# A change to a kernel

A Trainium2 kernel in raw Bass. Each change is traced through the code before it is run; then its result is given, and at the end why.

## The inputs

From the reference program:

~~~python
D_MODEL = 1024
BATCH = 1
SEQ = 512
DEPTH = 2
DEC_BATCH = 8
DEC_SEQ = 16
PAST_LEN = 256
CHUNK = 64
Q_BLOCK = 128
N_A = DEPTH // 2
N_B = DEPTH - N_A
SB_HEADS = 16
SB_HEAD_DIM = D_MODEL // SB_HEADS
SB_WIDTH = SB_HEADS * SB_HEAD_DIM
DA_HEADS = 8
DA_HEAD_DIM = D_MODEL // (2 * DA_HEADS)
DA_V_DIM = 2 * DA_HEAD_DIM
DA_WIDTH = DA_HEADS * DA_V_DIM
DA_QK_WIDTH = DA_HEADS * 2 * DA_HEAD_DIM
ROT_DIM = DA_HEAD_DIM // 4
ROPE_THETA = 500000.0
NORM_EPS = 1e-6
MASK_VALUE = -1e30
kernel_name = "yoco_stickbreak_diffattn_stream_step"
_drawn_inputs = setup_inputs
def setup_inputs(seed: int = 0) -> dict:
    key = jax.random.key(seed)
    ks = jax.random.split(key, 32)
    f32 = jnp.float32
    D = D_MODEL
    sd = D ** -0.5
    def nrm(k, shape, s=1.0):
        return jax.random.normal(k, shape, f32) * s
    def gain(k, shape):
        return 1.0 + 0.05 * jax.random.normal(k, shape, f32)
    return {
        "x_prompt": nrm(ks[0], (BATCH, SEQ, D)),
        "x_sample": nrm(ks[1], (DEC_BATCH, DEC_SEQ, D)),
        "c_prompt": nrm(ks[2], (BATCH, D)),
        "c_sample": nrm(ks[3], (DEC_BATCH, D)),
        "cache_a_k": nrm(ks[4], (N_A, DEC_BATCH, PAST_LEN, SB_HEADS, SB_HEAD_DIM)),
        "cache_a_v": nrm(ks[5], (N_A, DEC_BATCH, PAST_LEN, SB_HEADS, SB_HEAD_DIM)),
        "cache_b_k": nrm(ks[6], (DEC_BATCH, PAST_LEN, DA_HEADS, 2, DA_HEAD_DIM)),
        "cache_b_v": nrm(ks[7], (DEC_BATCH, PAST_LEN, DA_HEADS, DA_V_DIM)),
        "ln_pre_a": gain(ks[8], (N_A, D)),
        "ln_post_a": gain(ks[9], (N_A, D)),
        "mod_w_a": nrm(ks[10], (N_A, D, 3 * D), sd),
        "mod_b_a": nrm(ks[11], (N_A, 3 * D), 0.02),
        "w_in_a": nrm(ks[12], (N_A, D, 4 * SB_WIDTH), sd),
        "w_out_a": nrm(ks[13], (N_A, SB_WIDTH, D), SB_WIDTH ** -0.5),
        "ln_kv": gain(ks[14], (D,)),
        "mod_w_kv": nrm(ks[15], (D, 2 * D), sd),
        "mod_b_kv": nrm(ks[16], (2 * D,), 0.02),
        "w_kv_b": nrm(ks[17], (D, DA_QK_WIDTH + DA_WIDTH), sd),
        "ln_pre_b": gain(ks[18], (N_B, D)),
        "ln_post_b": gain(ks[19], (N_B, D)),
        "mod_w_b": nrm(ks[20], (N_B, D, 3 * D), sd),
        "mod_b_b": nrm(ks[21], (N_B, 3 * D), 0.02),
        "w_in_b": nrm(ks[22], (N_B, D, DA_QK_WIDTH + DA_WIDTH), sd),
        "w_out_b": nrm(ks[23], (N_B, DA_WIDTH, D), DA_WIDTH ** -0.5),
        "lambda_q1": nrm(ks[24], (N_B, DA_HEAD_DIM), 0.1),
        "lambda_k1": nrm(ks[25], (N_B, DA_HEAD_DIM), 0.1),
        "lambda_q2": nrm(ks[26], (N_B, DA_HEAD_DIM), 0.1),
        "lambda_k2": nrm(ks[27], (N_B, DA_HEAD_DIM), 0.1),
        "subln_b": gain(ks[28], (N_B, DA_V_DIM)),
    }
def setup_inputs(seed=0):
    import zlib
    import numpy as np
    out = dict(_drawn_inputs(seed))
    spreads = {}
    factors = {'mod_b_kv': 2.701, 'lambda_q1': 5.746, 'lambda_k1': 8.0}
    for name, (base, spread) in spreads.items():
        noise = np.random.default_rng([zlib.crc32(name.encode()), seed]).standard_normal(out[name].shape)
        drawn = base * np.exp(spread * noise) if base else spread * noise
        out[name] = __import__('jax').numpy.asarray(drawn.astype(out[name].dtype))
    for name, factor in factors.items():
        out[name] = (out[name] * factor).astype(out[name].dtype)
    return out
~~~

## The kernel

This version passes the check below. Parts that the changes do not touch are left out, as marked.

~~~python
import math
from contextlib import ExitStack
import numpy as np
import concourse.bass as bass
from concourse import mybir
from concourse.alu_op_type import AluOpType as ALU
F32 = mybir.dt.float32
BF16 = mybir.dt.bfloat16
F32R = mybir.dt.float32r
ACT = mybir.ActivationFunctionType
AX = mybir.AxisListType
P = 128
D = 1024
KT = D // P
SEQ = 512
NT = SEQ // P
NSEQ = 8
NEW = 16
TT = NT + 1
TOK = TT * P
PAST = 256
PK = PAST // P
KEYS = PAST + NEW
PAIRS = 8
HD = 64
NC = 512
# ... lines 27 to 33 left out
HEAD = 8
# ... lines 35 to 65 left out
def build(nc, i, o):
    ctx = ExitStack()
    with ctx:
        def sb(name, shape, dt=F32):
            return ctx.enter_context(nc.sbuf_tensor(name, shape, dt))
        def sem(name):
            return ctx.enter_context(nc.semaphore(name))
# ... lines 73 to 78 left out
        X, RA, RB, RC, RD, KN = (region(20) for _ in range(6))
        WR, RH = region(16), region(5)
# ... lines 81 to 84 left out
        def sub(r, a, n):
            return r[:, int(a * KB):int(a * KB) + n]
        def cut(r, a, /, **dims):
            names = " ".join(dims)
            return sub(r, a, math.prod(dims.values())).rearrange(f"p ({names}) -> p {names}", **dims)
# ... lines 90 to 95 left out
        G = [sb(f"gate_{l}", [P, 2, D]) for l in "ab"]
# ... lines 97 to 109 left out
        yvar = sb("yvar", [P, 3, TT])
# ... lines 111 to 116 left out
        gvec = [[sub(X, 8 * l + 4 * b, D) for b in range(2)] for l in range(2)]
        def msum(pos):
            return sub(RH, 3, NC) if pos % 2 == 0 else sub(RC, 16, NC) if pos < 4 else sub(X, 16, NC)
        xh, h32a = tok(KN), feat(RB)
        kT, qT, gT, v, knat, qnat = feat(RA), feat(RB), feat(RC), tok(RD), tok(KN), tok(RC)
        xh2, hkv32, hb32 = tok(RC), feat(RD), feat(RB)
        kbT, qbT, vb, kbn, qbn, obuf = feat(RA), feat(RB), tok(RD), tok(KN), tok(X), tok(X)
        ysb = tok(KN)
        junk = [sub(RH, 2 * b, NC) for b in range(2)]
        qz = cut(WR, 8, b=2, h=2, n=NC)
        AT = cut(KN, 0, h=2, j=NT, q=NC)
        vst = cut(KN, 16, b=2, j=NT, n=P)
        beta, stay, ex = cut(X, 0, b=4, n=NC), cut(X, 8, b=4, n=NC), cut(X, 16, b=2, n=NC)
        pr, wT = cut(KN, 0, b=2, c=2, n=NC), cut(KN, 8, b=2, n=NC)
        kc = [cut(KN, 8 * b, k=PK, n=D) for b in range(2)]
        vc = [cut(RD, 8 * b, k=PK, n=D) for b in range(2)]
        vnew = [sub(KN, 16, D), sub(RD, 16, D)]
        ktc = [cut(X, 8.5 * b, k=PAIRS, n=KEYS) for b in range(2)]
        qb = cut(X, 17, k=PAIRS, n=32)
# ... lines 136 to 142 stand in the diff
        swT = cut(KN, 18, k=3, n=WTW)
        gate0 = G[0][:, :, :].rearrange("p a n -> p (a n)")
        spr, cmat, osb = cut(gate0, 0, g=2, n=KEYS), cut(gate0, 3, g=2, n=P), cut(gate0, 4, b=2, n=2 * P)
        sq = cut(gate0, 0, b=2, n=D)
        ps = [ctx.enter_context(nc.psum_tensor(f"bank{b}", [P, NC], F32)) for b in range(8)]
        caches = {
# ... lines 149 to 151 left out
            "bv": i["cache_b_v"].rearrange("s (k p) h d -> s p k (h d)", p=P),
        }
        out_p = {
# ... lines 155 to 158 left out
            "bv": o["bv_p"].rearrange("b (t p) h d -> p (b t) (h d)", p=P),
# ... lines 160 to 168 left out
        bv_rows = o["bv_s"].rearrange("s q h d -> s q (h d)")
        o_scratch, x_scratch = i["o_scratch"], i["x_scratch"]
# ... lines 171 to 179 left out
        A0, YA, B0, YB = 0, 6, 8, 14
        dst_of = {"ak": knat, "av": v, "aq": qnat, "bk": kbn, "bv": vb, "bq": qbn}
        freed, count = {}, {"act": 0, "dve": 0}
        for ci, (kind, _, _) in enumerate(chunks):
# ... lines 184 to 198 left out
        s_const, s_mask, s_x, s_c, s_vec = sem("const_in"), sem("mask_in"), sem("x_in"), sem("c_in"), sem("vectors_in")
        s_maskb, s_silu_c, s_cz, s_lam, s_lamx, s_sub = (sem(n) for n in (
            "masks_cast", "silu_c", "c_zeroed", "lambda_dots", "lambda_exp", "subln_scaled"))
        s_gb, s_first = sem("gate_vectors_in"), [sem(f"first_in{n}") for n in range(4)]
        s_w, s_mw = [sem(f"weights_in{b}") for b in range(2)], [sem(f"mod_weights_in{b}") for b in range(2)]
        s_whi, s_wlo, s_wu = sem("w_high"), sem("w_low"), sem("w_slot_used")
        s_mu, s_macc, s_msum, s_mout, s_mdone = (sem(n) for n in (
            "mod_slot_used", "mod_first_summed", "mod_partial_read", "mod_out", "mod_read"))
        s_dve = sem("dve_chain")
        s_ss, s_var, s_sqrt, s_xh = sem("squares_summed"), sem("variance"), sem("sqrt_done"), sem("normed_ready")
        s_tr, s_trA, s_trV = sem("transposed"), sem("transposed_read_act"), sem("transposed_read_dve")
        s_pj, s_pjA, s_pjV = sem("projected"), sem("projected_read_act"), sem("projected_read_dve")
# ... lines 211 to 218 stand in the diff
        s_ghi, s_glo, s_g, s_gr = ([sem(f"g_{n}_{l}") for l in "ab"] for n in ("w_high", "w_low", "projected", "read"))
        a_qz, a_vst, a_z, a_sig, a_ex, a_mul, a_t, a_at, a_av, a_or = (sem("a_" + n) for n in (
            "q_staged", "v_staged", "z_ready", "sigmoids", "scanned", "a_ready", "t_ready", "at_ready", "o_ready", "o_read"))
        c_kt, c_krA, c_krV, c_q, c_z, c_sig, c_ex, c_mul, c_t, c_at, c_av, c_or = (sem("c_" + n) for n in (
            "k_transposed", "k_read_act", "k_read_dve", "q_staged", "z_ready", "sigmoids", "scanned",
            "a_ready", "t_ready", "at_ready", "o_ready", "o_read"))
        c_k, c_v, c_vn = ([sem(f"c_{n}_in{b}") for b in range(2)] for n in ("k", "v", "vnew"))
# ... lines 226 to 236 stand in the diff
            ci, s = divmod(n, SL)
            if s == SL - 1:
                eng.wait_ge(s_pj, TT * (ci + 1))
            else:
                eng.wait_ge(s_wu, (SL - 1) * ci + s + 1)
        def wait_read(eng, ci, t):
            for e, v_ in freed[ci, t]:
                eng.wait_ge({"act": s_pjA, "dve": s_pjV}[e], v_)
# ... lines 245 to 248 left out
        GROUPS = [("s", 0), ("s", 1)] + [("p", k) for k in range(KT)]
        tr_of, uses = {}, []
        for st in STAGES:
            tr_of[st] = []
            for g, (kind, k) in enumerate(GROUPS):
                affine = st in ("xa", "xb")
                engines = ["dve"] if (affine and kind == "s") or st == "og" else ["act", "dve"] if st == "xb" \
# ... lines 256 to 268 left out
        def tr_dst(dst, g):
            kind, k = GROUPS[g]
# ... lines 271 to 290 left out
        def _(sp):
            sp.dma_start(cin, i["cT"]).then_inc(s_c, 16)
            sp.dma_start(const[:, :], i["consts"]).then_inc(s_const, 16)
            sp.dma_start(first[0], i["mod_w_a"][0].rearrange("(k p) n -> p k n", p=P)[:, :, 0:NC]).then_inc(s_first[0], 16)
# ... lines 295 to 313 left out
            for l, (bias, ln) in enumerate(((i["mod_b_a"], i["ln_post_a"]), (i["mod_b_b"], i["ln_post_b"]))):
                sp.dma_start(gvec[l][0], bias[0, 2 * D:3 * D].partition_broadcast(P)).then_inc(s_gb, 16)
# ... lines 316 to 343 left out
            with sp.Fori(0, NSEQ // 2) as it:
                for b in range(2):
                    s = it * 2 + b
                    sp.wait_ge(c_kt, s * 4 + (HEAD - 4))
                    sp.dma_start(kc[b], caches["ak"][s]).then_inc(c_k[b], 16)
                    sp.wait_ge(c_av, s * 2 + (HEAD - 2))
                    sp.dma_start(vc[b], caches["av"][s]).then_inc(c_v[b], 16)
                    sp.dma_start(vnew[b][0:NEW, :], av_rows[s]).then_inc(c_vn[b], 16)
            sp.wait_ge(c_z, HEAD + 2 * NSEQ)
            sp.dma_start(x[:, 0:NT, :], i["x_prompt"].rearrange("b (t p) n -> p (b t) n", p=P)).then_inc(s_xr, 16)
            sp.dma_start(x[:, NT, :], i["x_sample"].rearrange("s q n -> (s q) n")).then_inc(s_xr, 16)
            for n in range(SL * YA + 2, SL * B0 + 2):
                load(n)
            for t in range(TT):
                sp.wait_ge(s_x2, t + 1)
                sp.dma_start(x_scratch[:, t, :], x[:, t, :]).then_inc(s_xs, 16)
            for n in range(SL * B0 + 2, SL * YB):
                load(n)
            gates(1, SL * YB)
            sp.wait_ge(s_glo[1], HEAD + PAIRS)
            load(SL * YB)
            load(SL * YB + 1)
            sp.wait_ge(b_or, HEAD + NT * PAIRS)
            sp.wait_ge(s_stored["bv"], 32)
            with sp.Fori(0, NSEQ // 2) as it:
                for b in range(2):
# ... lines 370 to 379 stand in the diff
            sp.dma_start(x[:, :, :], x_scratch).then_inc(s_xr, 16)
            for n in range(SL * YB + 2, SL * len(chunks)):
                load(n)
            for t in range(TT):
                sp.wait_ge(s_x2, TT + t + 1)
                sp.dma_start(out_p["y"][:, t, :] if t < NT else out_s["y"], x[:, t, :]).then_inc(s_out, 16)
            sp.wait_ge(s_out, 16 * TT)
# ... lines 387 to 393 stand in the diff
                zeros[0] += 1
                nc.gpsimd.memset(a, 0.0).then_inc(s_zero, 1)
                pool.wait_ge(s_zero, zeros[0])
            def store(name, src, ci):
# ... lines 398 to 400 left out
            def stage_q(p, b, src, done, scores, per):
                pool.wait_ge(scores, p * per + (HEAD - per))
                for h in range(2):
                    rows = slice(HD * h, HD * (h + 1))
                    nc.gpsimd.tensor_copy(qz[rows, b, h, :], src[rows, p, 0:SEQ]).then_inc(done, 1)
                    pool.wait_ge(done, p * 2 + (HEAD + h + 1))
            def stage_new(s, b, kt_src, q_src, kt_dst, q_dst, done, z_done):
                pool.wait_ge(z_done, s * 2 + HEAD)
                new = bass.ds(s * NEW + SEQ, NEW)
                copies = [(kt_dst[b][:, :, PAST:KEYS], kt_src[:, :, new]), (q_dst[0:HD, :, 0:NEW], q_src[0:HD, :, new]),
                          (q_dst[HD:P, :, NEW:32], q_src[HD:P, :, new])]
                for n, (dst, src) in enumerate(copies):
                    nc.gpsimd.tensor_copy(dst, src).then_inc(done, 1)
                    pool.wait_ge(done, s * 3 + (HEAD + n + 1))
# ... lines 415 to 423 left out
            with pool.Fori(0, PAIRS // 2) as it:
                for b in range(2):
# ... lines 426 to 428 left out
                    nc.gpsimd.tensor_copy(vst[:, b], v[:, 0:NT, bass.ts(p, P)]).then_inc(a_vst, 1)
                    pool.wait_ge(a_vst, p + (HEAD + 1))
            pool.wait_ge(a_or, HEAD + PAIRS)
            zero(qb)
            with pool.Fori(0, NSEQ // 2) as it:
                for b in range(2):
                    stage_new(it * 2 + b, b, kT, qT, ktc, qb, c_q, c_z)
            pool.wait_ge(s_rot, 1)
            store("bk", kbn, 9)
            store("bv", vb, 11)
# ... lines 439 to 443 left out
                zero(qz[0:HD, b, 1, :])
            with pool.Fori(0, PAIRS // 2) as it:
                for b in range(2):
                    stage_q(it * 2 + b, b, qbT, b_qz, b_s, NT)
# ... lines 448 to 471 stand in the diff
            nc.scalar.activation(cT[:, :, 0:ROWS], cin, ACT.Silu).then_inc(s_silu_c, 1)
            act.wait_ge(s_lam, 1)
            nc.scalar.activation(small[:, 2:4], small[:, 0:2], ACT.Exp).then_inc(s_lamx, 1)
            def square_sums(stage, dst, ready):
                for t in range(TT):
                    ready(t)
                    nc.scalar.activation(dst[:, t, :], x[:, t, :], ACT.Square,
# ... lines 479 to 492 left out
            def read(ci):
                kind, c = chunks[ci][0], chunks[ci][2]
                for t in range(TT):
                    for e, v_ in freed[ci, t]:
# ... lines 497 to 499 left out
                        if kind[0] == "y":
                            act.wait_ge(s_pjA, v_ - 1)
# ... lines 502 to 515 left out
            def read_transposes(stage, dst):
                for g, (n, es) in enumerate(tr_of[stage]):
                    if "act" in es:
                        act.wait_ge(s_tr, n + 1)
                        nc.scalar.activation(tr_dst(dst, g), tr_bank(n, g), ACT.Copy).then_inc(s_trA, 1)
# ... lines 521 to 537 left out
            def g_high(l, p, b):
                act.wait_ge(s_gw[l][b], (p - b) * 8 + 16)
                act.wait_ge(s_g[l], p * 2 + (HEAD - 2))
                nc.scalar.activation(whl[:, b, 0, :], wraw[b], ACT.Copy).then_inc(s_ghi[l], 1)
            def read_g(l, p, half):
                act.wait_ge(s_g[l], p * 2 + (HEAD + half + 1))
                nc.scalar.activation(gT[:, p, 320 * half:320 * (half + 1)], ps[7][:, 0:320], ACT.Copy).then_inc(s_gr[l], 1)
# ... lines 545 to 547 left out
            def sig(p, u):
# ... lines 549 to 552 left out
                nc.scalar.activation(stay[:, u % 4, 0:w], ps[u % 4][:, 0:w], ACT.Sigmoid, scale=-SCALE).then_inc(a_sig, 1)
            def read_at(p, u):
# ... lines 555 to 558 left out
                nc.scalar.activation(AT[:, h, 0:q + 1, P * q:P * (q + 1)],
                                     ps[4 + u % 2][:, 0:P * (q + 1)].rearrange("p (j n) -> p j n", j=q + 1),
                                     ACT.Copy).then_inc(a_at, 1)
# ... lines 562 to 586 left out
            def sig_s(s):
                for g in range(2):
# ... lines 589 to 591 left out
                    nc.scalar.activation(sstay[:, g, :], ps[2 + g][:, 0:KEYS], ACT.Sigmoid, scale=-SCALE).then_inc(c_sig, 1)
            def sample_a(s, b, more):
                if more:
                    read_k(ktc, c_kt, c_krA, s + 1, 1 - b)
                for g in range(2):
# ... lines 597 to 599 left out
                    nc.scalar.activation(sAT[0:NEW, g, 2, :], ps[4 + g][0:NEW, 2 * P:3 * P], ACT.Copy).then_inc(c_at, 1)
# ... lines 601 to 611 left out
            act.wait_ge(s_gr[0], HEAD + 2 * PAIRS)
# ... lines 613 to 618 left out
            def y_root(layer):
                act.wait_ge(s_yv, layer + 1)
                nc.scalar.activation(yvar[:, 2, :], yvar[:, 1, :], ACT.Sqrt).then_inc(s_ysr, 1)
            y_root(0)
            square_sums(1, xh2, lambda t: act.wait_ge(s_x2, t + 1))
# ... lines 624 to 630 left out
            act.wait_ge(s_xs, 16 * TT)
            stream(B0, YB)
            read_transposes("kb", kbT)
            read_transposes("qb", qbT)
            act.wait_ge(s_stored["bk"], 32)
            wait_stage_read(act, "qb")
            def exps(p, u):
                w = P * (NT - u)
                act.wait_ge(b_nb, p * NT + (HEAD + u + 1))
                act.wait_ge(b_t, p * NT + (HEAD + u - 1))
                for c in range(2):
                    nc.scalar.activation(pr[:, u % 2, c, 0:w], ps[2 * (u % 2) + c][:, 0:w], ACT.Exp,
                                         bias=small[:, 16 + 4 * u + c:17 + 4 * u + c], scale=SCALE,
                                         accum_out=small[:, 32 + 4 * u + c:33 + 4 * u + c]).then_inc(b_p, 1)
            def read_wt(p, u):
                w = P * (NT - u)
                act.wait_ge(b_t, p * NT + (HEAD + u + 1))
                act.wait_ge(b_o, p * NT + (HEAD + u - 1))
                nc.scalar.activation(wT[:, u % 2, 0:w], ps[4 + u % 2][:, 0:w], ACT.Copy).then_inc(b_wt, 1)
            def read_o(p, u):
                act.wait_ge(b_o, p * NT + (HEAD + u + 1))
# ... lines 652 to 678 stand in the diff
            pair_b(PAIRS - 2, 0, True)
            pair_b(PAIRS - 1, 1, False)
            def exps_s(s):
                for g in range(2):
                    act.wait_ge(d_nb, s * 2 + (HEAD + g + 1))
                    act.wait_ge(d_wt, s + HEAD)
                    nc.scalar.activation(spr[:, g, :], ps[2 + g][:, 0:KEYS], ACT.Exp, bias=small[:, 18 + g:19 + g],
                                         scale=SCALE, accum_out=small[:, 20 + g:21 + g]).then_inc(d_p, 1)
            def sample_b(s, b, more):
                if more:
                    read_k(ktcb, d_kt, d_krA, s + 1, 1 - b)
                act.wait_ge(d_wt, s + (HEAD + 1))
                act.wait_ge(d_o, s + HEAD)
                nc.scalar.activation(swT[:, 0:2, 0:P], ps[4][:, 0:2 * P].rearrange("p (k n) -> p k n", k=2), ACT.Copy)
                nc.scalar.activation(swT[0:NEW, 2, 0:P], ps[4][0:NEW, 2 * P:3 * P], ACT.Copy).then_inc(d_wtr, 1)
# ... lines 694 to 701 stand in the diff
            exps_s(0)
            with act.Fori(0, NSEQ // 2 - 1) as it:
                for b in range(2):
                    sample_b(it * 2 + b, b, True)
            sample_b(NSEQ - 2, 0, True)
# ... lines 707 to 713 stand in the diff
                    act.wait_ge(s_oin, 16)
                if t >= 2:
                    act.wait_ge(s_oss, t - 1)
                nc.scalar.activation(sq[:, t % 2, :], obuf[:, t, :], ACT.Square).then_inc(s_osq, 1)
# ... lines 718 to 723 left out
            stream(YB, len(chunks))
            y_root(1)
        @block.vector
        def _(dve):
# ... lines 728 to 732 left out
            for s in (a_ex, a_mul, a_or, c_ex, c_mul, c_or, c_krV, b_mx, b_nb, b_rc, b_c1, b_w, d_mx, d_nb, d_rc, d_rs,
                      d_cm, d_krV, *s_glo):
                dve.sem_inc(s, HEAD)
            nc.vector.memset(cT[:, :, ROWS:32], 0.0).then_inc(s_cz, 1)
            def norm(stage, dst):
                a, b = TT * stage, TT * (stage + 1)
                dve.wait_ge(s_ss, b)
                nc.vector.tensor_scalar(ss[:, a:b], ss[:, a:b], 1.0 / D, EPS, ALU.mult, ALU.add).then_inc(s_var, 1)
# ... lines 741 to 753 left out
            def finish_task(n):
# ... lines 755 to 757 left out
                if c < 4:
                    vi = {"a": 0, "kv": 2, "b": 4}[group] + c // 2
                    k = slice(4 * (c % 2), 4 * (c % 2) + 4)
                    dst = modT[:, vi, k, :]
                    bias = biasT[:, vi, k].unsqueeze(2).to_broadcast([P, 4, ROWS])
                    src = ps[7][:, 0:4 * ROWS].rearrange("p (k r) -> p k r", k=4)
                    if vi % 2 == 0:
                        nc.vector.tensor_tensor(dst, src, bias, ALU.add).then_inc(s_mdone, 1)
                    else:
# ... lines 767 to 769 left out
                        nc.vector.tensor_tensor(dst, dst, ln, ALU.mult).then_inc(s_mdone, 1)
                else:
                    layer = 0 if group == "a" else 1
                    half = slice(NC * (c - 4), NC * (c - 3))
                    dve.wait_ge(s_gb, 64)
                    dst = G[layer][:, r, half]
                    link(nc.vector.tensor_tensor(dst, ps[7][:, :], gvec[layer][0][:, half], ALU.add))
                    nc.vector.tensor_tensor(dst, dst, gvec[layer][1][:, half], ALU.mult).then_inc(s_mdone, 1)
# ... lines 778 to 787 left out
            def read(ci):
                kind, c = chunks[ci][0], chunks[ci][2]
                for t in range(TT):
                    for e, v_ in freed[ci, t]:
                        if e != "dve":
                            continue
                        dve.wait_ge(s_pj, TT * ci + t + 1)
                        if kind[0] == "y":
                            dst = ysb[:, t, NC * c:NC * (c + 1)]
# ... lines 797 to 803 stand in the diff
                    if n + 1 < SL * c1:
                        w_low(n + 1)
                    todo = tasks_of(ci - 1) if ci < YA else []
                    if s < len(todo):
# ... lines 808 to 816 left out
                    if n == SL * 10 - 1:
                        wait_chunk_read(dve, 9)
                        rotate(kbn, WR[:, 8 * KB:16 * KB])
            dve.wait_ge(s_vec, 64)
            link(nc.vector.tensor_tensor(lamv[:, 0:3:2, :], lamv[:, 0:3:2, :], lamv[:, 1:4:2, :], ALU.mult))
            nc.vector.tensor_reduce(small[:, 0:2], lamv[:, 0:3:2, :], AX.X, ALU.add).then_inc(s_lam, 1)
# ... lines 823 to 857 left out
            def read_transposes(stage, dst):
                for g, (n, es) in enumerate(tr_of[stage]):
                    if "dve" in es:
                        dve.wait_ge(s_tr, n + 1)
                        nc.vector.tensor_copy(tr_dst(dst, g), tr_bank(n, g)).then_inc(s_trV, 1)
            def rotate(a, tmp):
# ... lines 864 to 874 left out
                nc.vector.tensor_tensor(x2, tm[2], tm[0], ALU.add).then_inc(s_rot, 1)
# ... lines 876 to 881 left out
            def g_low(l, p, b):
                dve.wait_ge(s_ghi[l], p + (HEAD + 1))
                nc.vector.tensor_tensor(whl[:, b, 1, :], wraw[b], whl[:, b, 0, :].bitcast(F32), ALU.subtract)\
                    .then_inc(s_glo[l], 1)
            def scan(p, u):
                w = P * (UNITS[u][1] + 1)
                dve.wait_ge(a_sig, p * 8 + (HEAD + u + 1))
# ... lines 889 to 892 left out
            def mul(p, u):
# ... lines 894 to 896 left out
                nc.vector.tensor_tensor(b, b, ex[:, u % 2, 0:w - 1], ALU.mult).then_inc(a_mul, 1)
            def pair_a(p, b, more):
# ... lines 899 to 910 left out
                nc.vector.tensor_copy(qT[:, p, 0:SEQ], ps[6][:, :]).then_inc(a_or, 1)
# ... lines 912 to 931 left out
            def scans_s(s):
                for g in range(2):
                    dve.wait_ge(c_sig, s * 2 + (HEAD + g + 1))
# ... lines 935 to 938 left out
                for g in range(2):
                    dve.wait_ge(c_ex, s * 2 + (HEAD + g + 1))
                    bt = sbeta[:, g, 0:KEYS - 1]
                    nc.vector.tensor_tensor(bt, bt, sex[:, g, 0:KEYS - 1], ALU.mult).then_inc(c_mul, 1)
# ... lines 943 to 962 left out
            for k in range(KT):
                dve.wait_ge(s_gact, k + 1)
                nc.vector.tensor_tensor(qT[:, k, :], qT[:, k, :], gT[:, k, :], ALU.mult).then_inc(s_gate, 1)
# ... lines 966 to 969 left out
            def residual(layer):
                dve.wait_ge(s_pjA, freed[(YA, YB)[layer] + 1, TT - 1][0][1])
                link(nc.vector.tensor_tensor(yvar[:, 0, :], ysq[:, 0, :], ysq[:, 1, :], ALU.add))
                nc.vector.tensor_scalar(yvar[:, 1, :], yvar[:, 0, :], 1.0 / D, EPS, ALU.mult, ALU.add).then_inc(s_yv, 1)
                dve.wait_ge(s_ysr, layer + 1)
                link(nc.vector.reciprocal(yvar[:, 0, :], yvar[:, 2, :]))
# ... lines 976 to 988 stand in the diff
            for g, (n, es) in enumerate(tr_of["xb"]):
                dve.wait_ge(s_tr, n + 1)
                if GROUPS[g][0] == "p":
                    dve.wait_ge(s_trA, tr_done(n, "act"))
# ... lines 993 to 998 left out
            dve.wait_ge(s_xs, 16 * TT)
            stream(B0, YB)
            wait_chunk_read(dve, 13)
            rotate(qbn, WR[:, 8 * KB:16 * KB])
            read_transposes("kb", kbT)
            read_transposes("qb", qbT)
            dve.wait_ge(s_stored["bk"], 32)
            def maxes(p, u):
                w = P * (NT - u)
                mx, nb = small[:, 12:14], small[:, 16 + 4 * u:18 + 4 * u]
                dve.wait_ge(b_s, p * NT + (HEAD + u + 1))
                dve.wait_ge(b_nb, p * NT + (HEAD + u))
                for c in range(2):
                    ins = nc.vector.tensor_reduce(small[:, 12 + c:13 + c], ps[2 * (u % 2) + c][:, 0:w], AX.X, ALU.max)
                ins.then_inc(b_mx, 1)
                dve.wait_ge(b_mx, p * NT + (HEAD + u + 1))
                nc.vector.tensor_scalar(nb, mx, -SCALE, None, ALU.mult).then_inc(b_nb, 1)
            def combine(p, u):
                w = P * (NT - u)
                l, r, c1 = 32 + 4 * u, 34 + 4 * u, 48 + u
                dve.wait_ge(b_p, p * (2 * NT) + (HEAD + 2 * u + 2))
                dve.wait_ge(b_or, p * NT + (HEAD + u + 1 - NT))
                nc.vector.reciprocal(small[:, r:r + 2], small[:, l:l + 2]).then_inc(b_rc, 1)
                dve.wait_ge(b_rc, p * NT + (HEAD + u + 1))
                nc.vector.scalar_tensor_tensor(small[:, c1:c1 + 1], small[:, l:l + 1], small[:, r + 1:r + 2], neglam[:, :],
                                               ALU.mult, ALU.mult).then_inc(b_c1, 1)
                dve.wait_ge(b_c1, p * NT + (HEAD + u + 1))
# ... lines 1026 to 1047 stand in the diff
            pair_b(PAIRS - 2, 0, True)
            pair_b(PAIRS - 1, 1, False)
            def soft_s(s):
                for g in range(2):
                    dve.wait_ge(d_s, s * 2 + (HEAD + g + 1))
                    nc.vector.tensor_reduce(small[:, 16 + g:17 + g], ps[2 + g][:, 0:KEYS], AX.X, ALU.max).then_inc(d_mx, 1)
                    dve.wait_ge(d_mx, s * 2 + (HEAD + g + 1))
                    nc.vector.tensor_scalar(small[:, 18 + g:19 + g], small[:, 16 + g:17 + g], -SCALE, None, ALU.mult)\
                        .then_inc(d_nb, 1)
                for g in range(2):
                    dve.wait_ge(d_p, s * 2 + (HEAD + g + 1))
                    nc.vector.reciprocal(small[:, 22 + g:23 + g], small[:, 20 + g:21 + g]).then_inc(d_rc, 1)
                    dve.wait_ge(d_rc, s * 2 + (HEAD + g + 1))
                    nc.vector.tensor_tensor(small[:, 24 + g:25 + g], small[:, 22 + g:23 + g], sgn[:, :], ALU.mult).then_inc(d_rs, 1)
                    dve.wait_ge(d_rs, s * 2 + (HEAD + g + 1))
                    nc.vector.tensor_scalar(cmat[:, g, :], const[:, C_PAIR + P * g:C_PAIR + P * (g + 1)],
                                            small[:, 24 + g:25 + g], None, ALU.mult).then_inc(d_cm, 1)
            dve.wait_ge(b_or, HEAD + NT * PAIRS)
# ... lines 1066 to 1074 left out
            for t in range(TT):
                dve.wait_ge(s_osq, t + 1)
                nc.vector.tensor_reduce(small[:, 8 * t:8 * t + 8], sq[:, t % 2, :].rearrange("p (h e) -> p h e", h=PAIRS),
                                        AX.X, ALU.add).then_inc(s_oss, 1)
            dve.wait_ge(s_oss, TT)
            nc.vector.tensor_scalar(small[:, 0:40], small[:, 0:40], 1.0 / P, EPS, ALU.mult, ALU.add).then_inc(s_ov, 1)
# ... lines 1081 to 1096 left out
        def _(pe):
            for s in (a_z, a_t, a_av, c_kt, c_z, c_t, c_av, b_s, b_t, b_o, d_kt, d_s, d_wt, d_o, *s_g):
                pe.sem_inc(s, HEAD)
# ... lines 1100 to 1140 left out
            def transposes(stage, src, ready=None, after=None):
                for g, (n, es) in enumerate(tr_of[stage]):
# ... lines 1143 to 1146 left out
                    kind, k = GROUPS[g]
# ... lines 1148 to 1190 left out
            def gate(l, p, b, n):
                half, kq = divmod(n, 4)
                if n == 0:
                    pe.wait_ge(s_glo[l], p + (HEAD + 1))
                if kq == 0:
                    pe.wait_ge(s_gr[l], p * 2 + (HEAD + half))
                w = [whl[:, b, a, :].rearrange("p (k n) -> p k n", k=KT) for a in range(2)]
                for k in (2 * kq, 2 * kq + 1):
                    tt = slice(320 * half, 320 * (half + 1))
                    last = parts(ps[7][:, 0:320], (w[0][:, k, :], w[1][:, k, :]), (hhi[:, k, tt], hlo[:, k, tt]),
                                 k == 0, k == KT - 1)
                if kq == 3:
                    last.then_inc(s_g[l], 1)
# ... lines 1204 to 1207 left out
            def scores_a(p, b, u):
                h, q = UNITS[u]
                w = P * (q + 1)
                if u < 2:
                    pe.wait_ge(a_qz, p * 2 + (HEAD + u + 1))
                pe.wait_ge(a_sig, p * 8 + (HEAD + u - 3))
                mm(ps[u % 4][:, 0:w], qz[:, b, h, P * q:P * (q + 1)], kT[:, p, 0:w], start=True, stop=True)
                mm(ps[u % 4][:, P * q:w], identb, mask_sb, start=False, stop=True, skip_group_check=True).then_inc(a_z, 1)
            def turn_a(p, u):
                h, q = UNITS[u]
                pe.wait_ge(a_mul, p * 8 + (HEAD + u + 1))
                pe.wait_ge(a_at, p * 8 + (HEAD + u - 1))
# ... lines 1220 to 1222 left out
            def values_a(p, b):
                pe.wait_ge(a_at, p * 8 + (HEAD + 8))
                pe.wait_ge(a_vst, p + (HEAD + 1))
# ... lines 1226 to 1249 left out
            def turn_k(kcs, k_in, ready, done, s, b):
                pe.wait_ge(k_in[b], (s - b) * 8 + 16)
# ... lines 1252 to 1270 left out
            def sample_a(s, b, more):
                if more:
                    turn_k(kc, c_k, c_kt, (c_krA, c_krV), s + 1, 1 - b)
                for g in range(2):
                    pe.wait_ge(c_mul, s * 2 + (HEAD + g + 1))
                    pe.wait_ge(c_at, s * 2 + (HEAD + g - 1))
# ... lines 1277 to 1284 left out
                for g in range(2):
                    pe.wait_ge(c_at, s * 2 + (HEAD + g + 1))
# ... lines 1287 to 1294 left out
            pe.wait_ge(s_gr[0], HEAD + 2 * PAIRS)
# ... lines 1296 to 1303 left out
            pe.wait_ge(c_at, HEAD + 2 * NSEQ)
            pe.wait_ge(c_krA, HEAD + 2 * NSEQ)
# ... lines 1306 to 1318 left out
            def scores_b(p, b, u):
                q = NT - 1 - u
                w = P * (q + 1)
                if u == 0:
                    pe.wait_ge(b_qz, p * 2 + (HEAD + 2))
                pe.wait_ge(b_p, p * (2 * NT) + (HEAD + 2 * u - 2))
                for c in range(2):
                    mm(ps[2 * (u % 2) + c][:, 0:w], qz[:, b, c, P * q:P * (q + 1)], kbT[:, p, 0:w], start=True, stop=True)
                    last = mm(ps[2 * (u % 2) + c][:, P * q:w], identb, mask_da, start=False, stop=True, skip_group_check=True)
                last.then_inc(b_s, 1)
            def turn_b(p, u):
                pe.wait_ge(b_w, p * NT + (HEAD + u + 1))
                pe.wait_ge(b_wt, p * NT + (HEAD + u - 1))
                for j in range(NT - u):
                    last = tp(ps[4 + u % 2][:, P * j:P * (j + 1)], pr[:, u % 2, 0, P * j:P * (j + 1)], ident)
                last.then_inc(b_t, 1)
            def values_b(p, u):
                pe.wait_ge(b_wt, p * NT + (HEAD + u + 1))
                pe.wait_ge(b_or, p * NT + (HEAD + u))
                for j in range(NT - u):
                    last = mm(ps[6][:, 0:P], wT[:, u % 2, P * j:P * (j + 1)], vb[:, j, bass.ts(p, P)],
# ... lines 1340 to 1367 stand in the diff
                for b in range(2):
                    pair_b(it * 2 + b, b, True)
            pair_b(PAIRS - 2, 0, True)
            pair_b(PAIRS - 1, 1, False)
            def sample_b(s, b, more):
                if more:
                    turn_k(kcb, d_k, d_kt, (d_krA, d_krV), s + 1, 1 - b)
                pe.wait_ge(d_cm, s * 2 + (HEAD + 2))
                pe.wait_ge(d_wtr, s + HEAD)
                for k in range(3):
                    w = P if k < 2 else NEW
                    for g in range(2):
                        last = mm(ps[4][0:w, P * k:P * (k + 1)], spr[:, g, P * k:P * k + w], cmat[:, g, :],
                                  start=g == 0, stop=g == 1)
# ... lines 1382 to 1389 stand in the diff
                    for k in range(3):
# ... lines 1391 to 1397 stand in the diff
            pe.wait_ge(s_zero, 11)
            pe.wait_ge(b_or, HEAD + NT * PAIRS)
            turn_k(kcb, d_k, d_kt, (d_krA, d_krV), 0, 0)
            scores_s(0, ktcb, 0, qbb, (d_krA, d_krV), d_q, d_s, d_p, False)
            with pe.Fori(0, NSEQ // 2 - 1) as it:
# ... lines 1403 to 1406 left out
            pe.wait_ge(d_or, HEAD + NSEQ)
            transposes("og", obuf, lambda t: pe.wait_ge(s_og, TT - t))
            wait_stage_read(pe, "og")
            for ci in range(YB, len(chunks)):
                project(ci, "yb")
_OUTS = [("y_p", (1, SEQ, D)), ("y_s", (NSEQ, NEW, D)), ("ak_p", (1, 1, SEQ, 16, HD)), ("av_p", (1, 1, SEQ, 16, HD)),
         ("bk_p", (1, SEQ, 8, 2, HD)), ("bv_p", (1, SEQ, 8, P)), ("ak_s", (1, NSEQ, NEW, 16, HD)),
         ("av_s", (1, NSEQ, NEW, 16, HD)), ("bk_s", (NSEQ, NEW, 8, 2, HD)), ("bv_s", (NSEQ, NEW, 8, P))]
def kernel(**inputs):
# ... lines 1416 to 1431 left out
    ins = {n: nc.dram_tensor(f"in_{n}", x.shape, F32, kind="ExternalInput").ap() for n, x in arrays.items()}
    outs = {n: nc.dram_tensor(f"out_{n}", shape, F32, kind="ExternalOutput").ap() for n, shape in _OUTS}
    ins["x_scratch"] = nc.dram_tensor("x_scratch", (P, TT, D), F32, kind="Internal").ap()
    ins["o_scratch"] = nc.dram_tensor("o_scratch", (NSEQ, NEW, 2, 4, P), F32, kind="Internal").ap()
# ... lines 1436 to 1438 left out
~~~

## The check

Each version is built for the chip and then run in the instruction-level simulator with its race detector on. The run must end, and the outputs must be finite and agree with the reference within bounds. A version can fail by a data race, a semaphore race, a deadlock, NaN or inf, wrong values, a read of memory that it has not written, or a refusal by the build. The simulator fills memory that was never written with NaN and refuses most reads of bytes that still belong to an earlier tile.

## Change 1, to the kernel above

~~~diff
--- before.py
+++ after.py
@@ -136,7 +136,8 @@
         sbeta, sstay, sex = (cut(WR, 8 + 2.25 * b, g=2, n=KEYS) for b in range(3))
         sAT = cut(RH, 0, g=2, k=3, n=P)
         kcb = [cut(RD, 8 * b, k=PK, n=D) for b in range(2)]
-        vcb, vnewb = cut(WR, 8, k=PK, n=D), sub(RD, 16, D)
+        vcb = [kbT[:, 4 * b:4 * b + 4, 0:SEQ].rearrange("p (k c) n -> p k c n", c=2) for b in range(2)]
+        vnewb = [qbT[:, 2 * b:2 * b + 2, 0:SEQ] for b in range(2)]
         ktcb = [cut(KN, 8.5 * b, k=PAIRS, n=KEYS) for b in range(2)]
         qbb = cut(KN, 17, k=PAIRS, n=32)
         WTW = P + NEW
@@ -211,8 +212,8 @@
         s_hhi, s_hlo = sem("h_high"), sem("h_low")
         s_stored = {n: sem("stored_" + n) for n in ("ak", "av", "bk", "bv")}
         s_rot = sem("rotated")
-        s_yv, s_ysr, s_yt, s_x2, s_xr, s_xs = (sem(n) for n in (
-            "y_variance", "y_sqrt", "y_scaled", "x_updated", "x_back", "x_spilled"))
+        s_yv, s_ysr, s_x2, s_xr, s_xs = (sem(n) for n in (
+            "y_variance", "y_sqrt", "x_updated", "x_back", "x_spilled"))
         s_gact, s_gate = sem("gate_silu"), sem("gated")
         s_zero = sem("zeroed")
         s_gw = [[sem(f"g_weights_in{l}{b}") for b in range(2)] for l in "ab"]
@@ -226,11 +227,11 @@
         b_qz, b_s, b_mx, b_nb, b_p, b_rc, b_c1, b_w, b_t, b_wt, b_o, b_or = (sem("b_" + n) for n in (
             "q_staged", "s_ready", "max", "neg_max", "p_ready", "reciprocal", "coefficient", "w_ready", "t_ready",
             "wt_ready", "o_ready", "o_read"))
-        (d_v, d_vn, d_kt, d_krA, d_krV, d_q, d_s, d_mx, d_nb, d_p, d_rc, d_rs, d_cm, d_wt, d_wtr, d_o, d_or, d_out, d_left) = (
-            sem("d_" + n) for n in ("v_in", "vnew_in", "k_transposed", "k_read_act", "k_read_dve", "q_staged", "s_ready",
+        (d_kt, d_krA, d_krV, d_q, d_s, d_mx, d_nb, d_p, d_rc, d_rs, d_cm, d_wt, d_wtr, d_o, d_or) = (
+            sem("d_" + n) for n in ("k_transposed", "k_read_act", "k_read_dve", "q_staged", "s_ready",
                                     "max", "neg_max", "p_ready", "reciprocal", "row_scale", "combiner", "wt_ready",
-                                    "wt_read", "o_ready", "o_read", "o_out", "o_left"))
-        d_k = [sem("d_k_in0"), sem("d_k_in1")]
+                                    "wt_read", "o_ready", "o_read"))
+        d_k, d_v, d_vn, d_out = ([sem(f"d_{n}{b}") for b in range(2)] for n in ("k_in", "v_in", "vnew_in", "o_out"))
         s_osq, s_oss, s_ov, s_osr, s_og, s_oin, s_out = (sem(n) for n in (
             "o_squares", "o_sums", "o_var", "o_sqrt", "o_scaled", "o_sample_in", "y_stored"))
         def wait_slot_used(eng, n):
@@ -370,10 +371,12 @@
                     s = it * 2 + b
                     sp.wait_ge(d_kt, s * 4 + (HEAD - 4))
                     sp.dma_start(kcb[b], caches["bk"][s]).then_inc(d_k[b], 16)
-                    sp.wait_ge(d_o, s + HEAD)
-                    sp.dma_start(vcb, caches["bv"][s]).then_inc(d_v, 16)
-                    sp.dma_start(vnewb[0:NEW, :], bv_rows[s]).then_inc(d_vn, 16)
-            sp.wait_ge(d_out, 16 * 4 * NSEQ)
+                    sp.wait_ge(d_o, s + (HEAD - 1))
+                    for k in range(PK):
+                        sp.dma_start(vcb[b][:, k], caches["bv"][s, :, k].rearrange("p (c n) -> p c n", c=2)).then_inc(d_v[b], 16)
+                    sp.dma_start(vnewb[b][0:NEW], bv_rows[s].rearrange("q (c n) -> q c n", c=2)).then_inc(d_vn[b], 16)
+            for b in range(2):
+                sp.wait_ge(d_out[b], HEAD + 16 * 4 * NSEQ // 2)
             sp.dma_start(obuf[:, NT, :].rearrange("p (g j n) -> p g j n", g=2, j=4),
                          o_scratch.rearrange("s q g j n -> (s q) g j n")).then_inc(s_oin, 16)
             sp.wait_ge(s_tr, tr_of["og"][-1][0] + 1)
@@ -387,7 +390,7 @@
             sp.wait_ge(s_stored["bk"], 32)
         @block.gpsimd
         def _(pool):
-            for s in (a_qz, a_vst, c_q, b_qz, d_q, d_left):
+            for s in (a_qz, a_vst, c_q, b_qz, d_q):
                 pool.sem_inc(s, HEAD)
             zeros = [0]
             def zero(a):
@@ -448,24 +451,12 @@
             pool.wait_ge(b_or, HEAD + NT * PAIRS)
             zero(qbb)
             zero(swT[:, :, P:WTW])
-            def rows_out(s, b):
-                pool.wait_ge(d_or, s + (HEAD + 1))
-                for j in range(4):
-                    pool.dma_start(o_scratch[s][:, :, j, :],
-                                   osb[32 * j:32 * j + NEW, b].rearrange("p (g n) -> p g n", g=2)).then_inc(d_out, 16)
-                pool.wait_ge(d_out, s * 64 + 64)
-                pool.sem_inc(d_left, 1)
-            stage_new(0, 0, kbT, qbT, ktcb, qbb, d_q, d_s)
-            with pool.Fori(0, NSEQ // 2 - 1) as it:
-                for b in range(2):
-                    stage_new(it * 2 + (b + 1), 1 - b, kbT, qbT, ktcb, qbb, d_q, d_s)
-                    rows_out(it * 2 + b, b)
-            stage_new(NSEQ - 1, 1, kbT, qbT, ktcb, qbb, d_q, d_s)
-            rows_out(NSEQ - 2, 0)
-            rows_out(NSEQ - 1, 1)
+            with pool.Fori(0, NSEQ // 2) as it:
+                for b in range(2):
+                    stage_new(it * 2 + b, b, kbT, qbT, ktcb, qbb, d_q, d_s)
         @block.scalar
         def _(act):
-            for s in (a_sig, a_at, c_sig, c_krA, c_at, b_p, b_wt, b_or, d_p, d_krA, d_wtr, d_or, *s_ghi, *s_gr):
+            for s in (a_sig, a_at, c_sig, c_krA, c_at, b_p, b_wt, b_or, d_p, d_krA, d_wtr, d_or, *d_out, *s_ghi, *s_gr):
                 act.sem_inc(s, HEAD)
             act.wait_ge(s_c, 16)
             act.wait_ge(s_cz, 1)
@@ -652,27 +643,22 @@
                 nc.scalar.activation(obuf[:, NT - 1 - u, bass.ts(p, P)], ps[6][:, 0:P], ACT.Copy,
                                      scale=small[:, 34 + 4 * u:35 + 4 * u]).then_inc(b_or, 1)
             def pair_b(p, b, more):
-                read_wt(p, 0)
-                exps(p, 2)
-                if more:
-                    g_high(1, p + 1, 1 - b)
-                read_wt(p, 1)
-                read_o(p, 0)
-                exps(p, 3)
-                read_g(1, p, 0)
-                read_wt(p, 2)
-                read_o(p, 1)
-                if more:
-                    exps(p + 1, 0)
-                read_wt(p, 3)
-                read_o(p, 2)
-                if more:
-                    exps(p + 1, 1)
+                for u in range(NT):
+                    if u < NT - 1:
+                        exps(p, u + 1)
+                    elif more:
+                        exps(p + 1, 0)
+                    read_wt(p, u)
+                    if u:
+                        read_o(p, u - 1)
+                    if u == 0 and more:
+                        g_high(1, p + 1, 1 - b)
+                    if u == 2:
+                        read_g(1, p, 0)
+                read_o(p, NT - 1)
                 read_g(1, p, 1)
-                read_o(p, 3)
             g_high(1, 0, 0)
             exps(0, 0)
-            exps(0, 1)
             with act.Fori(0, PAIRS // 2 - 1) as it:
                 for b in range(2):
                     pair_b(it * 2 + b, b, True)
@@ -694,8 +680,12 @@
                 if more:
                     exps_s(s + 1)
                 act.wait_ge(d_o, s + (HEAD + 1))
-                act.wait_ge(d_left, s + (HEAD - 1))
+                act.wait_ge(d_out[b], (s - b) * 32 + HEAD)
                 nc.scalar.activation(osb[:, b], ps[5][:, 0:2 * P], ACT.Copy).then_inc(d_or, 1)
+                act.wait_ge(d_or, s + (HEAD + 1))
+                for j in range(4):
+                    act.dma_start(o_scratch[s][:, :, j, :],
+                                  osb[32 * j:32 * j + NEW, b].rearrange("p (g n) -> p g n", g=2)).then_inc(d_out[b], 16)
             act.wait_ge(b_or, HEAD + NT * PAIRS)
             act.wait_ge(b_w, HEAD + NT * PAIRS)
             read_k(ktcb, d_kt, d_krA, 0, 0)
@@ -707,7 +697,8 @@
             sample_b(NSEQ - 1, 1, False)
             act.wait_ge(s_gr[1], HEAD + 2 * PAIRS)
             w_high(SL * YB)
-            act.wait_ge(d_out, 16 * 4 * NSEQ)
+            for b in range(2):
+                act.wait_ge(d_out[b], HEAD + 16 * 4 * NSEQ // 2)
             act.wait_ge(d_wt, HEAD + NSEQ)
             for t in range(TT):
                 if t == NT:
@@ -797,7 +788,11 @@
                             dve.wait_ge(s_pjA, freed[ci, t][0][1])
                         else:
                             dst = dst_of[kind][:, t, NC * (c % 2):NC * (c % 2 + 1)]
-                        nc.vector.tensor_copy(dst, ps[t][:, :]).then_inc(s_pjV, 1)
+                        if kind[0] == "y":
+                            gate = G[int(ci >= YB)][:, int(t == NT), NC * c:NC * (c + 1)]
+                            nc.vector.tensor_tensor(dst, ps[t][:, :], gate, ALU.mult).then_inc(s_pjV, 1)
+                        else:
+                            nc.vector.tensor_copy(dst, ps[t][:, :]).then_inc(s_pjV, 1)
             def stream(c0, c1):
                 for n in range(SL * c0, SL * c1):
                     ci, s = divmod(n, SL)
@@ -976,13 +971,8 @@
                 dve.wait_ge(s_xr, 32 + 16 * layer)
                 dve.wait_ge(s_pjV, freed[(YA, YB)[layer] + 1, TT - 1][1][1])
                 for t in range(TT):
-                    nc.vector.scalar_tensor_tensor(ysb[:, t, :], ysb[:, t, :], yvar[:, 0, t:t + 1],
-                                                   G[layer][:, int(t == NT), :], ALU.mult, ALU.mult).then_inc(s_yt, 1)
-                    if t >= 1:
-                        dve.wait_ge(s_yt, layer * TT + t)
-                        nc.vector.tensor_tensor(x[:, t - 1, :], x[:, t - 1, :], ysb[:, t - 1, :], ALU.add).then_inc(s_x2, 1)
-                dve.wait_ge(s_yt, layer * TT + TT)
-                nc.vector.tensor_tensor(x[:, NT, :], x[:, NT, :], ysb[:, NT, :], ALU.add).then_inc(s_x2, 1)
+                    nc.vector.scalar_tensor_tensor(x[:, t, :], ysb[:, t, :], yvar[:, 0, t:t + 1], x[:, t, :],
+                                                   ALU.mult, ALU.add).then_inc(s_x2, 1)
             residual(0)
             norm(1, xh2)
             w_low(SL * B0)
@@ -1026,22 +1016,17 @@
                 nc.vector.scalar_tensor_tensor(pr[:, u % 2, 0, 0:w], pr[:, u % 2, 1, 0:w], small[:, c1:c1 + 1],
                                                pr[:, u % 2, 0, 0:w], ALU.mult, ALU.add).then_inc(b_w, 1)
             def pair_b(p, b, more):
-                maxes(p, 2)
-                combine(p, 1)
-                if more:
-                    g_low(1, p + 1, 1 - b)
-                maxes(p, 3)
-                combine(p, 2)
-                if more:
-                    maxes(p + 1, 0)
-                combine(p, 3)
-                if more:
-                    maxes(p + 1, 1)
-                    combine(p + 1, 0)
+                for u in range(NT):
+                    combine(p, u)
+                    if u < 2:
+                        maxes(p, u + 2)
+                    elif more:
+                        maxes(p + 1, u - 2)
+                    if u == 0 and more:
+                        g_low(1, p + 1, 1 - b)
             g_low(1, 0, 0)
             maxes(0, 0)
             maxes(0, 1)
-            combine(0, 0)
             with dve.Fori(0, PAIRS // 2 - 1) as it:
                 for b in range(2):
                     pair_b(it * 2 + b, b, True)
@@ -1340,28 +1325,17 @@
                               start=j == 0, stop=j == NT - 1 - u)
                 last.then_inc(b_o, 1)
             def pair_b(p, b, more):
-                gate(1, p, b, 0)
-                turn_b(p, 0)
-                scores_b(p, b, 2)
-                gate(1, p, b, 1)
-                turn_b(p, 1)
-                values_b(p, 0)
-                gate(1, p, b, 2)
-                scores_b(p, b, 3)
-                gate(1, p, b, 3)
-                turn_b(p, 2)
-                values_b(p, 1)
-                gate(1, p, b, 4)
-                if more:
-                    scores_b(p + 1, 1 - b, 0)
-                gate(1, p, b, 5)
-                turn_b(p, 3)
-                values_b(p, 2)
-                gate(1, p, b, 6)
-                if more:
-                    scores_b(p + 1, 1 - b, 1)
-                gate(1, p, b, 7)
-                values_b(p, 3)
+                for u in range(NT):
+                    if u < 2:
+                        scores_b(p, b, u + 2)
+                    elif more:
+                        scores_b(p + 1, 1 - b, u - 2)
+                    gate(1, p, b, 2 * u)
+                    turn_b(p, u)
+                    if u:
+                        values_b(p, u - 1)
+                    gate(1, p, b, 2 * u + 1)
+                values_b(p, NT - 1)
             scores_b(0, 0, 0)
             scores_b(0, 0, 1)
             with pe.Fori(0, PAIRS // 2 - 1) as it:
@@ -1382,8 +1356,8 @@
                 last.then_inc(d_wt, 1)
                 if more:
                     scores_s(s + 1, ktcb, 1 - b, qbb, (d_krA, d_krV), d_q, d_s, d_p, False)
-                pe.wait_ge(d_v, s * 16 + 16)
-                pe.wait_ge(d_vn, s * 16 + 16)
+                pe.wait_ge(d_v[b], (s - b) * 16 + 32)
+                pe.wait_ge(d_vn[b], (s - b) * 8 + 16)
                 pe.wait_ge(d_wtr, s + (HEAD + 1))
                 pe.wait_ge(d_or, s + HEAD)
                 for g in range(2):
@@ -1391,7 +1365,7 @@
                         w = P if k < 2 else NEW
                         for j in range(4):
                             hh = 4 * g + j
-                            v_ = vcb[:, k, P * hh:P * (hh + 1)] if k < 2 else vnewb[0:NEW, P * hh:P * (hh + 1)]
+                            v_ = vcb[b][:, k, g, P * j:P * (j + 1)] if k < 2 else vnewb[b][0:NEW, g, P * j:P * (j + 1)]
                             last = mm(ps[5][32 * j:32 * j + 32, P * g:P * (g + 1)], swT[0:w, k, NEW * hh:NEW * hh + 32], v_,
                                       start=k == 0, stop=k == 2, skip_group_check=True)
                 last.then_inc(d_o, 1)
~~~

### Trace

1. Hunks in order.
- Layout: `vcb[b]` moves from WR to `kbT[:, 4b:4b+4, 0:SEQ]` (region RA); `vnewb[b]` moves from RD to `qbT[:, 2b:2b+2, 0:SEQ]` (region RB).
- `s_yt` is dropped.
- `d_left` is dropped; `d_v`, `d_vn`, `d_out` become pairs.
- SP: the value wait becomes `d_o >= s + HEAD - 1`; two DMAs on `d_v[b]`, one on `d_vn[b]`; end waits on `d_out[b]`.
- Pool: no `d_left` start value.
- Pool: `rows_out` is removed; a plain `stage_new` loop remains.
- ACT: `d_out[0..1]` start at HEAD = 8.
- ACT `pair_b` is reordered; prologue `exps(0, 1)` is gone.
- ACT `sample_b`: waits `d_out[b]`, then issues the four `o_scratch` DMAs.
- ACT end waits on `d_out[b]`.
- DVE `read`: y chunks are multiplied by `G` out of PSUM.
- `residual`: one fused instruction per tile.
- DVE `pair_b` is reordered; prologue `combine(0, 0)` is gone.
- PE `pair_b` is reordered.
- PE `sample_b`: new waits and new indexing of `v_`.

2. Bytes of the new buffers. `TOK` = 640, so `kbT` is [P, 8, 640]. `vcb[0]` is rows 0..3, columns 0..511, viewed [P, 2, 2, 512]; `vcb[1]` is rows 4..7. `vnewb[0]` is rows 0..1 of `qbT`, `vnewb[1]` rows 2..3, columns 0..511. Does the sample phase still need those bytes? `stage_new` reads `kt_src[:, :, new]` with `new = ds(s * NEW + SEQ, NEW)`: columns 512..527 for s = 0, 624..639 for s = 7. These lie outside 0..511. The prompt readers are `scores_b` (`kbT[:, p, 0:w]`) and `stage_q` (`src[rows, p, 0:SEQ]`). SP waits `b_or >= HEAD + NT * PAIRS` = 40 before the loop. The last `read_o` follows `values_b`, `read_wt`, `turn_b`, `combine`, `exps` and `scores_b` through semaphores; `scores_b(7, ., 0)` waited `b_qz >= 24`, the last `stage_q` copy. Both prompt readers have finished.

3. Does `read_o(p, u)` on ACT touch RB? It writes `obuf` (region X). `kcb` stays in RD KB 0..16. `gate` reads `hhi`/`hlo`, whose definitions are left out; their placement cannot be judged here.

4. Value indexing. The DMA source is `p (c n)` with c = 2, n = 512: c = g holds heads 4g..4g+3. `vcb[b][:, k, g, P*j:P*(j+1)]` is column 512g + 128j = 128·hh. Same data as before. Each `v_` is one contiguous run of 128 elements. DMA destinations have 512-element runs; partitions come from dim 0 only.

5. Are the memory locations legal? `kbT`, `qbT` are read by PE as matmul operands earlier. Line 3 defines `F32R`; `feat`, `mm`, `tp` are left out. The Trainium skill, "DMA: Bandwidth & Descriptors", says a float32r destination always casts and a cast needs the GpSimd queue. The dtype of `feat` is not printed; `kbT` is written by `tensor_copy` and `qT` by `tensor_tensor` with no bitcast visible, while `whl` alone shows `.bitcast(F32)`. No printed line makes `vcb[b]` float32r, so no refusal follows.

6. Slot reuse of `vcb[b]`. `d_o` starts at 8 and gains 1 per sample. SP waits `s + 7`: s = 0 needs 7, s = 1 needs 8 (both pass), s = 2 needs 9 (values of sample 0 done, slot 0 free), s = 7 needs 14 (sample 5 done, slot 1 free). PE waits `d_v[b] >= (s - b)*16 + 32`: s = 0, 1 → 32; s = 2, 3 → 64; s = 6, 7 → 128, four trips of 32. `d_vn[b]`: 16, 16, 32, 32, ..., 64. Can the next load fill the count? The load for s + 2 waits on `d_o` of s, which comes after PE's wait. Each wait is the full total in flight.

7. `d_out[b]`. Start 8, plus 64 per sample. ACT waits `(s - b)*32 + 8`: s = 0, 1 → 8; s = 2, 3 → 72; s = 6, 7 → 200. End value 8 + 256 = 264 = `HEAD + 16*4*NSEQ // 2`. The DMAs of s are issued after that wait, so no surplus meets it. The copy into `osb[:, b]` is fenced from its DMAs by `act.wait_ge(d_or, s + HEAD + 1)`. The same skill page asks that a DMA semaphore be 0 at first DMA use and be waited in multiples of 16; `d_out[b]` now starts at 8 through `act.sem_inc`. Is the start increment ordered? It is issued by ACT's sequencer at its first lines, ahead of ACT's own DMAs. SP's wait for 264 can be met only by 8 plus all sixteen DMAs, since 256 alone falls short. The arithmetic is unambiguous; whether the builder or detector refuses a mixed DMA and sequencer semaphore is not shown by any printed line. This stays a risk.

8. Removed `rows_out` waits: `d_or`, `d_out`, `d_left`, all replaced in step 7. Pool's `stage_new(s)` waits `d_s >= 2s + 8`, scores of s−1, as in the old order. `pe.wait_ge(s_zero, 11)` is untouched.

9. Prompt loop, deadlock. Orders for p, writing S, G, T, V on PE; E, W, O on ACT; C, M on DVE.
PE: S2 G0 T0 G1 S3 G2 T1 V0 G3 S0' G4 T2 V1 G5 S1' G6 T3 V2 G7 V3.
ACT: E1 W0 gh E2 W1 O0 E3 W2 O1 rg0 E0' W3 O2 O3 rg1.
DVE: C0 M2 gl C1 M3 C2 M0' C3 M1'.
S2 needs `b_p >= 8p+10` (E0, done). E1 needs M1 (earlier). C0 needs E0; T0 needs C0; W0 needs T0. M2 needs S2; E2 needs M2 and `b_t >= 4p+9` (T0). S3 needs E1. C1, T1, W1, V0, O0 follow. E3 needs M3, T1. S0' needs `b_p >= 8p+14` (E2) and `b_qz` for p+1; `stage_q(p+1)` waits `b_s >= 4p+8`, scores of p−1. G4 waits `s_gr >= 2p+9` (rg0). On ACT rg0 comes after W2, and W2 waits `b_t >= 4p + HEAD + 3`, which is T2. On PE, T2 comes after G4.

10. Check of that cycle with numbers, p = 0, u = 2. PE: `gate(1, p, b, 2*u)` has n = 4, `half, kq = 1, 0`, so `pe.wait_ge(s_gr[1], 0 + 8 + 1)` = 9. `s_gr[1]` starts at 8; only `read_g` increments it. ACT at u = 2 runs `exps(0, 3)`, `read_wt(0, 2)`, `read_o(0, 1)`, then `read_g(1, 0, 0)`. `read_wt(0, 2)` waits `b_t >= 0 + 8 + 2 + 1` = 11. `b_t` is 10 after T0 and T1; the third increment is in `turn_b(0, 2)`, written directly after `gate(1, 0, b, 4)`. PE blocks at `s_gr[1] >= 9`, ACT blocks at `b_t >= 11`. In the old order `read_g(1, p, 0)` stood before `read_wt(p, 2)` and `turn_b(p, 2)` before gate 4. The cycle is closed on every schedule.

11. Earlier places: the gated `read` and `residual(0)` run before this. `tensor_tensor(dst, ps[t], gate)` has one PSUM input, legal on VectorE. `G[0]` is written by DVE in `finish_task`, long before; the ordering waits between are partly left out, and the `link` calls in later modulation tasks fence these DVE writes. `residual` keeps `s_pjV`, `s_xr` waits and the reciprocal's `link`; `s_x2` still counts TT per layer. (y·G)·r equals y·r·G up to rounding, given `ysq` comes from ACT's read of PSUM (lines left out). `sq` aliasing `G[0]` concerns only the later phase; layer 1 uses `G[1]`.

12. Races before the hang in pair 0: E1 writes `pr[:, 1]` after `b_t >= 8`; C1 reads it after `b_p >= 12`; M2 and C0 use separate `small` columns. PSUM banks 0..3 reuse is fenced by `b_p`. Nothing unordered appears.

13. Weighing. The PE/ACT cycle of step 10 is certain and is met in the first prompt pair of layer b, before any sample-phase code of steps 2 to 8 runs. A build refusal over `d_out` or a dtype is only possible and rests on unprinted behaviour. The forecast is a deadlock.

Verdict before the run: it deadlocks (chance of passing: 2 in 100).

### Result

The version deadlocked.

~~~text
DeadlockException: Deadlock detected!
simulate(): machine quiescent with 17 timeline(s) still parked — deadlock:
  Core 0: PE waits for ACT, ACT waits for PE.
  The program has branches, so an instruction said to be still to come may never run.
  Core 0: PE is stuck at I-7837 (Matmult, kernel.py:1088): g_read_b (Sem165) is 8 and must be >= 9. ACT I-1957 (Activation, kernel.py:535) would add 1, but comes 6 instructions after I-1934, where ACT is stuck; 7 more instructions would add to it.
  Core 0: ACT is stuck at I-1934 (EventSemaphore, just before kernel.py:640): b_t_ready (Sem202) is 10 and must be >= 11. PE I-7743 (Matmult, kernel.py:1318) adds 1 on each pass of its loop, and PE is stuck in that loop at I-7837; 15 more instructions would add to it.
  Core 0: SP is stuck at I-9021 (FusedRegOps, just before kernel.py:330
~~~

## Trying a fix

Step 10 of the trace found this fault: `g_read_b` 8 against 9 is PE's wait in `gate(1, 0, b, 4)`, and `b_t_ready` 10 against 11 is ACT's in `read_wt(0, 2)`. The repair puts `read_g(1, p, 0)` in ACT's u = 1 turn. The SP line is cut.

~~~diff
--- before.py
+++ after.py
@@ -654,5 +654,5 @@
                     if u == 0 and more:
                         g_high(1, p + 1, 1 - b)
-                    if u == 2:
+                    if u == 1:
                         read_g(1, p, 0)
                 read_o(p, NT - 1)
~~~

`read_g(1, p, 0)` now needs only `gate` n = 3, which PE issues after `values_b(p, 0)` and before `gate` n = 4. Then `turn_b(p, 2)` can feed `read_wt(p, 2)`. `exps(p, 3)` moves behind the read, but `scores_b(p + 1, 1 - b, 0)` needs only `exps(p, 2)`, so no new cycle forms. The remaining risk is a fault in the sample phase that the hang hid, in the moved value buffers or `d_out`; their counts agree when recounted. Chance of passing: 84 in 100.

The patched version passed the check.

The run confirms that the hang is gone, and the sample phase passes too; it was not run on a chip. The patch cures the fault and keeps the whole change. It gives up only the chance for `exps(p, 3)` to run ahead of the `gate` n = 3 read. One detail of the forecast is false: `scores_b(p + 1, 1 - b, 0)` does not need only `exps(p, 2)`, for at `u == 0` it also waits for `b_qz`.

## Why change 1 failed

The rule comes from the code and the message: an engine blocked at a wait issues nothing behind it. Before the change, ACT ran `read_g(1, p, 0)` before `read_wt(p, 2)`, and PE ran `turn_b(p, 2)` before `gate(1, p, b, 4)`. A chip would hang too (not run): the Trainium skill, "Debugging Trainium Hangs", lists unsatisfiable semaphore waits as a cause.

The trace in hindsight. Steps 9 and 10 decided it. Three details slip without touching the verdict. Step 5 says that PE reads `qbT` as a matmul operand earlier, but in the printed lines only Pool reads the q values in it (`stage_q`, `stage_new`), and `scores_b` takes `qz` and `kbT`. Step 5 also places `F32R` at line 3; it is line 9. Step 8 lists `d_left` among the waits of `rows_out`, which only incremented it; the wait stood in ACT's `sample_b`. Steps 3, 5 and 11 rested on left-out lines (`hhi`/`hlo`, `feat`, `ysq`). The patched version moves `read_g` alone, so it keeps the start value 8 on `d_out[b]` and the new `vcb`/`vnewb` placement: the doubts of steps 5 and 7 are settled for the build and the simulator. That settles nothing for the chip, where step 7's departure from the skill's rule (DMA semaphore 0 at first use) is not run.

To carry over. When a raw Bass change reorders calls on one engine or more, write out each engine's order and check every wait with numbers for the first trip, a later trip and the last one. The incrementing instruction must not stand behind a wait that only an instruction later on the waiting engine can meet, be it directly or through further waits on other engines.
